# A change to a kernel

A Trainium2 kernel in Tile. Each change is traced through the code before it is run; then its result is given, and at the end why.

## The inputs

From the reference program:

~~~python
D_MODEL = 1024
BATCH = 1
SEQ = 512
DEPTH = 2
N_A = DEPTH // 2
N_B = DEPTH - N_A
EPS = 1e-6
D_FF = ((8 * D_MODEL + 3 * 256 - 1) // (3 * 256)) * 256
SSM_EXPAND = 2
D_INNER = SSM_EXPAND * D_MODEL
SSM_HEADDIM = 64
SSM_HEADS = D_INNER // SSM_HEADDIM
SSM_STATE = 128
SSM_GROUPS = 4
SSM_HPG = SSM_HEADS // SSM_GROUPS
CONV_W = 4
SSD_CHUNK = 256
D_XBC = D_INNER + 2 * SSM_GROUPS * SSM_STATE
D_SSM_IN = D_INNER + D_XBC + SSM_HEADS
NSA_HEADS = 16
NSA_KV_HEADS = 4
NSA_GROUP = NSA_HEADS // NSA_KV_HEADS
NSA_HEAD_DIM = 64
CMP_BLOCK = 32
CMP_STRIDE = 16
CMP_HIDDEN = 256
SEL_BLOCK = 64
N_SEL = 16
WINDOW = 512
Q_BLOCK = 128
N_BRANCH = 3
D_NSA_Q = NSA_HEADS * NSA_HEAD_DIM + NSA_HEADS * N_BRANCH
D_KV = 6 * NSA_KV_HEADS * NSA_HEAD_DIM
ROPE_THETA = 500000.0
ROT_DIMS = NSA_HEAD_DIM // 4
DEPTH_2 = 1
CHUNK = 64
GDN_HEADS = 4
GDN_HEAD_DIM = 128
GDN_WIDTH = GDN_HEADS * GDN_HEAD_DIM
GDN_CONV = 4
SB_HEADS = 8
SB_HEAD_DIM = 64
SB_WIDTH = SB_HEADS * SB_HEAD_DIM
def setup_inputs(seed=0):
    out = dict(first_inputs(seed))
    for name, value in second_inputs(seed + 1).items():
        if name != "x":
            out[name + "_2"] = value
    return out
def setup_inputs(seed=0):
    import zlib
    import numpy as np
    out = dict(_drawn_inputs(seed))
    spreads = {}
    factors = {'cmp_pos_k': 6.69,
     'norm_mix_pre_2': 4.022,
     'gdn_norm_w_2': 59.022,
     'norm_mix_post_2': 19.195,
     'norm_ffn_pre_2': 54.252,
     'norm_ffn_post_2': 103.796}
    for name, (base, spread) in spreads.items():
        noise = np.random.default_rng([zlib.crc32(name.encode()), seed]).standard_normal(out[name].shape)
        drawn = base * np.exp(spread * noise) if base else spread * noise
        out[name] = __import__('jax').numpy.asarray(drawn.astype(out[name].dtype))
    for name, factor in factors.items():
        out[name] = (out[name] * factor).astype(out[name].dtype)
    return out
~~~

## The kernel

This version passes the check below. Parts that the changes do not touch are left out, as marked.

~~~python
import math
from contextlib import ExitStack
from itertools import chain, islice
import numpy as np
import concourse.bass as bass
import concourse.tile as tile
from concourse import mybir
F32 = mybir.dt.float32
FR = mybir.dt.float32r
I32 = mybir.dt.int32
AF = mybir.ActivationFunctionType
ALU = mybir.AluOpType
AX = mybir.AxisListType
PSUM = bass.MemoryType.PSUM
NEG = -1.0e30
# ... lines 16 to 28 left out
def layout(i):
# ... lines 30 to 98 left out
    cm = np.where(16 * np.arange(32)[None, :] + 31 <= t[:, None], 0.0, NEG).astype(np.float32)
# ... lines 100 to 102 left out
    gm = [np.where(q < r, NEG, 0.0), np.where(q >= r, -NEG, 0.0), np.eye(64)[p % 64]]
# ... lines 104 to 111 left out
    d["k_sb"] = np.stack([p[:, None] > p[None, :], p[None, :] > p[:, None],
                          np.where(p[None, :] <= p[:, None], NEG, 0.0)], axis=1).astype(np.float32)
    d["k_qs"] = np.where(np.arange(32) < 2, 128.0 ** -0.5, 1.0).astype(np.float32)[:, None]
    d["k_ident"] = np.eye(128, dtype=np.float32)
    d["k_mask"] = np.where(p[None, :] < p[:, None], NEG, 0.0).astype(np.float32)
    d["k_sel"] = np.concatenate([np.eye(32)] * 2).astype(np.float32)
    return d
class Kern:
    def __init__(self, ctx, tc, A):
# ... lines 121 to 158 left out
        nc.scalar.activation(out=ct[:, 0], in_=self.cs, func=AF.Tanh, scale=0.5)
# ... lines 160 to 169 left out
    def touch(self, t):
        c = t[(slice(None),) + (0,) * (len(t.shape) - 2) + (slice(0, 1),)]
        if t.dtype == FR:
            self.nc.vector.tensor_tensor(out=c, in0=self.ones[:, 0:1], in1=self.ones[:, 0:1], op=ALU.subtract)
# ... lines 174 to 195 left out
    def wload(self, src, n=1024, eng=None):
# ... lines 197 to 200 left out
        (eng or nc.vector).tensor_tensor(out=t[:, 1, 0:n], in0=raw, in1=t[:, 0, 0:n], op=ALU.subtract)
        self.tick()
        return t
    def split(self, h, l, src):
        self.nc.scalar.activation(out=h, in_=src, func=AF.Copy)
        self.nc.vector.tensor_tensor(out=l, in0=src, in1=h, op=ALU.subtract)
# ... lines 207 to 211 left out
    def rsqrt(self, out, ss, mult, alloc=None):
# ... lines 213 to 231 left out
    def dot(self, w, out):
        self.nc.vector.scalar_tensor_tensor(out=w, in0=w, scalar=1.0, in1=self.cs, op0=ALU.mult, op1=ALU.mult,
                                            accum_out=out)
# ... lines 235 to 243 left out
    def shift_scale(self, sh_src, sc_src, bsh, bsc, norm, name):
        nc = self.nc
        T = self.const.tile([128, 8], F32, name="T" + name)
        G = self.const.tile([128, 8], F32, name="G" + name)
# ... lines 248 to 253 left out
    def start(self, weights):
# ... lines 255 to 259 left out
        G = self.const.tile([128, 8], F32, name="Gm0")
        T = self.const.tile([128, 8], F32, name="Tm0")
        tiles, done = [], []
        for kt in range(8):
# ... lines 264 to 277 left out
            nc.scalar.activation(out=v, in_=ps, func=AF.Identity, scale=G[:, k], bias=T[:, k])
# ... lines 279 to 327 left out
    def neg_rstd(self, src, mult, k):
# ... lines 329 to 332 left out
        for h in range(2):
            nc.scalar.activation(out=self.junk[k], in_=src[:, 512 * h:512 * h + 512], func=AF.Square,
                                 scale=math.sqrt(mult * big), accum_out=ss[:, h:h + 1])
# ... lines 336 to 343 left out
    def norm_T(self, i, sets):
        nc = self.nc
        tk = slice(128 * i, 128 * i + 128)
        for q in range(2):
# ... lines 348 to 352 left out
            for G, T, hT in sets:
                v = self.t2.tile([128, 4, 128], F32, name="v", tag="t2")
                for k in range(4):
                    kt = 4 * q + k
                    if T is None:
                        nc.scalar.activation(out=v[:, k], in_=ps[:, k], func=AF.Copy, scale=G[:, kt:kt + 1])
                    else:
                        nc.scalar.activation(out=v[:, k], in_=ps[:, k], func=AF.Identity,
                                             scale=G[:, kt:kt + 1], bias=T[:, kt:kt + 1])
# ... lines 362 to 444 left out
    def mamba(self, hT, first, gc, after):
        nc, A, tc = self.nc, self.A, self.tc
        with ExitStack() as es:
# ... lines 448 to 462 left out
            nc.scalar.activation(out=ea, in_=ea, func=AF.Exp)
# ... lines 464 to 472 left out
            nc.scalar.activation(out=e, in_=pd, func=AF.Abs, bias=hp[:, 0:1])
            nc.scalar.activation(out=e, in_=e, func=AF.Exp, scale=-1.0)
# ... lines 475 to 478 left out
            def decays():
# ... lines 480 to 492 left out
                nc.vector.tensor_tensor(out=acsR[32:64], in0=acs, in1=acsR[0:32], op=ALU.subtract)
# ... lines 494 to 507 left out
                nc.scalar.activation(out=tdt, in_=tdt, func=AF.Exp)
                nc.vector.tensor_tensor(out=tdt, in0=tdt, in1=dtok[:, 0:2], op=ALU.mult)
            nx = [0]
            def conv(ps, f, out):
# ... lines 512 to 515 left out
                nc.scalar.activation(out=acc, in_=ps, func=AF.Identity, scale=cw[:, f, 3:4], bias=cb_[:, f:f + 1])
# ... lines 517 to 529 left out
            def tiles(g, ts):
# ... lines 531 to 533 left out
                for t in ts:
# ... lines 535 to 546 left out
                    else:
                        th = self.t2.tile([128, 512], F32, name="cth", tag="t2")
                        nc.scalar.activation(out=th, in_=ps, func=AF.Tanh, scale=0.5)
# ... lines 550 to 552 left out
            def ssd(g):
# ... lines 554 to 595 left out
                def decayed(j):
                    M = []
                    for q in range(2):
# ... lines 599 to 607 left out
                        for c in range(2):
                            nc.scalar.activation(out=mb[:, c, 1], in_=pb[:, 256 * c + 128:256 * c + 256], func=AF.Exp,
                                                 bias=ntok[:, 2 * c, h:h + 1])
                        ce = two.tile([128, 256], F32, name="ce", tag="ce")
                        nc.scalar.activation(out=ce, in_=pb[:, 256:512], func=AF.Exp)
                        nc.scalar.activation(out=mb[:, :, 0::2], in_=mb[:, :, 0::2], func=AF.Exp)
# ... lines 614 to 621 left out
                for j in range(4):
# ... lines 623 to 625 left out
                    py = self.psC.tile([128, 512], F32, name="py", tag="c")
                    vs = [slice(128 * j + 64 * q, 128 * j + 64 * q + 64) for q in range(2)]
                    for c in range(2):
                        o = 256 * c
                        for q in range(2):
                            nc.tensor.matmul(py[64 * q:64 * q + 64, o:o + 256], lhsT=xdt[:, 2 * c, vs[q]],
                                             rhs=M[q][0][:, c, 0:256], start=True, stop=False)
                        for q in range(2):
                            nc.tensor.matmul(py[64 * q:64 * q + 64, o + 128:o + 256], lhsT=xdt[:, 2 * c + 1, vs[q]],
                                             rhs=M[q][0][:, c, 256:384], start=False, stop=(c == 0))
                    for q in range(2):
                        nc.tensor.matmul(py[64 * q:64 * q + 64, 256:512], lhsT=st[:, vs[q]], rhs=M[q][1],
                                         start=False, stop=True)
                    f = 4 * g + j
                    yv = two.tile([128, 512], F32, name="yv", tag="yv")
                    nc.vector.scalar_tensor_tensor(out=yv, in0=xs[j], scalar=dcol[:, f:f + 1], in1=py,
                                                   op0=ALU.mult, op1=ALU.add)
                    nc.vector.tensor_tensor(out=zs[j], in0=yv, in1=zs[j], op=ALU.mult)
                    if sqs is None:
                        sqs = one.tile([128, 512], F32, name="sqs", tag="sqs")
                        nc.scalar.activation(out=sqs, in_=zs[j], func=AF.Square)
                    else:
                        sq = two.tile([128, 512], F32, name="sq", tag="yv")
                        nc.scalar.activation(out=sq, in_=zs[j], func=AF.Square)
                        nc.vector.tensor_tensor(out=sqs, in0=sq, in1=sqs, op=ALU.add)
                    gh, gl = gT[j // 2][:, 0, j % 2], gT[j // 2][:, 1, j % 2]
                    nc.scalar.activation(out=gh, in_=zs[j], func=AF.Copy, scale=ncol[:, f:f + 1])
                    nc.vector.scalar_tensor_tensor(out=gl, in0=zs[j], scalar=ncol[:, f:f + 1],
                                                   in1=gh, op0=ALU.mult, op1=ALU.subtract)
                    if j < 3:
                        yield
                ps = self.psB.tile([128, 512], F32, name="px", tag="at")
                for i in range(4):
                    nc.tensor.matmul(ps[:, i:i + 1], lhsT=sqs[:, 128 * i:128 * i + 128], rhs=self.ones[:, 0:1],
                                     start=True, stop=True)
                rg = self.sm.tile([128, 4], F32, name="rg", tag="rg")
                self.rsqrt(rg, ps[:, 0:4], 0.25 / 512)
                nc.vector.tensor_scalar(out=rg, in0=rg, scalar1=0.5, scalar2=None, op0=ALU.mult)
                done[g] = gT, rg
                yield
            def output(g):
                gT, rg = done.pop(g)
                ws = [self.wload(A["ssm_out"][4 * g + j]) for j in range(4)]
                gp = None
                if g == 3:
                    self.load_x()
                    self.flush()
                    gp = self.rows(gc)
                yield from self.out_steps(gT, ws, 4, self.sink(ysum, g == 0, g == 3,
                                                               lambda i: (self.post(i, ysum[i], gp), after(i)),
                                                               rstd=rg))
            PAT = ((2, 1, 1, 1, 1, 2), (2, 3, 2, 2, 2, 2), (2, 3, 2, 2, 2, 2), (2, 3, 1, 1, 1, 0))
            for _ in tiles(0, range(6)):
                pass
            for g in range(4):
                dense = chain(output(g - 1) if g else (), tiles(g, range(6, 10)), tiles(g + 1, range(6)) if g < 3 else ())
                for n, _ in zip(PAT[g], ssd(g)):
                    for _ in islice(dense, n):
                        pass
                for _ in dense:
                    pass
            for _ in output(3):
                pass
    def proj_tok(self, hT, srcs, evac):
        ws = [self.wload(s, eng=self.nc.gpsimd) for s in srcs]
        for i in range(4):
            tk = slice(128 * i, 128 * i + 128)
            ps = self.psA.tile([128, 512], F32, name="ptok", tag="mm")[:, 0:256]
            for kt in range(8):
                h, w = hT[kt // 2][:, :, i, kt % 2], ws[kt // 4]
                a = slice((kt % 4) * 256, (kt % 4) * 256 + 256)
                self.mm3(ps, h[:, 0], h[:, 1], w[:, 0, a], w[:, 1, a], kt == 0, kt == 7)
            evac(i, ps)
    def spill_x(self):
        self.xd = self.dp.tile([512, 1024], F32, name="xd", tag="xd")
        for i in range(4):
            self.nc.sync.dma_start(out=self.xd[128 * i:128 * i + 128], in_=self.x[i])
    def nsa(self, hkv, query_input, gc, after):
        nc, A, tc = self.nc, self.A, self.tc
        with ExitStack() as es:
            P = lambda name, bufs: es.enter_context(tc.tile_pool(name=name, bufs=bufs))
            one, two, three, pp, pq = P("n1", 1), P("n2", 2), P("n3", 2), P("npp", 2), P("npt", 3)
            mrow = one.tile([128, 512], F32, name="mrow")
            nc.gpsimd.memset(mrow, 0.0)
            pm = self.psB.tile([128, 512], F32, name="pm", tag="at")
            nc.tensor.transpose(pm[:, 0:128], self.maskR.bitcast(F32), self.ident)
            nc.vector.tensor_copy(mrow[:, 384:512], pm[:, 0:128])
            ENG = [nc.gpsimd, nc.gpsimd, nc.gpsimd, nc.gpsimd]
            rope = one.tile([128, 2, 4, 8], F32, name="rope")
            nc.sync.dma_start(out=rope, in_=A["k_rope"])
            cmR = one.tile([128, 4, 32], FR, name="cmR")
            tmp = self.t2.tile([128, 512], F32, name="cmt", tag="t2")
            nc.sync.dma_start(out=tmp[:, 0:128], in_=A["k_cmask"].rearrange("p a b -> p (a b)"))
            nc.scalar.activation(out=cmR, in_=tmp[:, 0:128], func=AF.Copy)
            kcT = one.tile([128, 4, 2, 32], F32, name="kcT")
            vcr = one.tile([128, 4, 64], F32, name="vcr")
            vbd = one.tile([128, 4, 64], F32, name="vbd")
            nc.gpsimd.memset(kcT, 0.0)
            nc.gpsimd.memset(vcr, 0.0)
            nc.gpsimd.memset(vbd, 0.0)
            t2xs = []
            for z in range(2):
                t2x = self.s8.tile([128, 4, 512], F32, name="kc2", tag="s8")
                t2xs.append(t2x)
                nc.vector.memset(t2x[64:128, :, 511:512], 0.0)
                for m, ps in enumerate(self.proj_halves(hkv, [(A["w_kvT"][2 * z + m], 128) for m in range(2)])):
                    for e in range(2):
                        r = slice(64 * e, 64 * e + 64)
                        nc.scalar.activation(out=t2x[0:64, 2 * m + e], in_=ps[r], func=AF.Copy)
                        nc.vector.tensor_copy(t2x[64:128, 2 * m + e, 0:511], ps[r, 1:512])
            for z, nm in enumerate("kv"):
                t2x = t2xs[z]
                pe = two.tile([128, 16], F32, name="pe", tag="pe")
                w2 = self.t2.tile([128, 2, 64], F32, name="w2", tag="t2")
                nc.sync.dma_start(out=pe, in_=A["pe_" + nm])
                nc.sync.dma_start(out=w2, in_=A["w2_" + nm])
                ph = [self.psB.tile([128, 512], F32, name=f"ph{m}", tag="at") for m in range(2)]
                pa = self.t2.tile([128, 256], F32, name="pa", tag="t2")
                for j in range(16):
                    if j % 4 == 0:
                        w1 = self.raw(A["w1_" + nm][j // 4])
                    wj = w1[:, 256 * (j % 4):256 * (j % 4) + 256]
                    for m in range(2):
                        nc.tensor.matmul(ph[m][:, 0:124], lhsT=wj[:, 128 * m:128 * m + 128],
                                         rhs=t2x[:, :, 2 * j:2 * j + 481:16], start=(j == 0), stop=(j == 15))
                    if j == 0:
                        nc.vector.tensor_scalar(out=pa, in0=wj, scalar1=pe[:, 0:1], scalar2=None, op0=ALU.mult)
                    else:
                        nc.vector.scalar_tensor_tensor(out=pa, in0=wj, scalar=pe[:, j:j + 1], in1=pa,
                                                       op0=ALU.mult, op1=ALU.add)
                hid = self.t2.tile([128, 2, 124], F32, name="hid", tag="t2")
                pb = self.psB.tile([128, 512], F32, name="pbias", tag="at")
                for m in range(2):
                    nc.tensor.matmul(pb[:, m:m + 1], lhsT=pa[:, 128 * m:128 * m + 128], rhs=self.ones[:, 0:1],
                                     start=True, stop=True)
                bias = two.tile([128, 2], F32, name="bias", tag="bias")
                nc.vector.tensor_copy(bias, pb[:, 0:2])
                for m in range(2):
                    u = self.t2.tile([128, 124], F32, name="u", tag="t2")
                    th = self.t2.tile([128, 124], F32, name="th", tag="t2")
                    nc.vector.tensor_scalar(out=u, in0=ph[m][:, 0:124], scalar1=bias[:, m:m + 1], scalar2=0.5,
                                            op0=ALU.add, op1=ALU.mult)
                    nc.scalar.activation(out=th, in_=u, func=AF.Tanh)
                    nc.vector.scalar_tensor_tensor(out=hid[:, m], in0=th, scalar=1.0, in1=u,
                                                   op0=ALU.add, op1=ALU.mult)
                pc = self.psB.tile([128, 512], F32, name="pc", tag="at")
                if z == 0:
                    for m in range(2):
                        nc.tensor.matmul(pc[0:64, 0:124], lhsT=w2[:, m], rhs=hid[:, m], start=(m == 0), stop=(m == 1))
                    v = pc[0:64, 0:124].rearrange("p (h n) -> p h n", h=4)
                    nc.scalar.activation(out=kcT[0:64, :, 0, 0:31], in_=v, func=AF.Copy)
                    nc.vector.tensor_copy(kcT[64:128, :, 1, 0:31], v)
                else:
                    for g in range(4):
                        for m in range(2):
                            nc.tensor.matmul(pc[0:31, 64 * g:64 * g + 64], lhsT=hid[:, m, 31 * g:31 * g + 31],
                                             rhs=w2[:, m], start=(m == 0), stop=(m == 1))
                    for r in range(4):
                        nc.vector.tensor_copy(vcr[32 * r:32 * r + 31], pc[0:31, 0:256])
            hq = query_input()
            def rot(t):
                x1, x2 = t[:, :, :, 0:8], t[:, :, :, 8:16]
                cs, sn = [rope[:, k].unsqueeze(2).to_broadcast([128, 4, 4, 8]) for k in range(2)]
                tb = self.t2.tile([128, 4, 4, 4, 8], F32, name="rt", tag="t2")
                tt = [tb[:, k] for k in range(4)]
                for o, a, b in ((0, x1, cs), (1, x2, sn), (2, x2, cs), (3, x1, sn)):
                    nc.vector.tensor_tensor(out=tt[o], in0=a, in1=b, op=ALU.mult)
                nc.vector.tensor_tensor(out=x1, in0=tt[0], in1=tt[1], op=ALU.subtract)
                nc.vector.tensor_tensor(out=x2, in0=tt[2], in1=tt[3], op=ALU.add)
            def transp(dst, src, i, pool):
# ... lines 796 to 801 left out
            for b in range(2):
# ... lines 803 to 807 left out
                for i in range(4):
# ... lines 809 to 811 left out
                    nc.vector.tensor_tensor(out=sl, in0=src, in1=sh, op=ALU.subtract)
# ... lines 813 to 819 left out
            pg = self.psA.tile([128, 512], F32, name="pg", tag="mm")[0:48]
            self.proj_T(hq, w, pg, 48)
            gt = self.t2.tile([128, 512], F32, name="gt", tag="t2")[0:48]
            nc.scalar.activation(out=gt, in_=pg, func=AF.Tanh, scale=0.5)
            ps = self.psA.tile([128, 4, 128], F32, name="pgt", tag="mm")
            for i in range(4):
                nc.tensor.transpose(ps[:, i, 0:48], gt[:, 128 * i:128 * i + 128], self.ident[0:48, 0:48])
            gate = one.tile([128, 4, 48], F32, name="gate")
            nc.vector.tensor_scalar(out=gate, in0=ps[:, :, 0:48], scalar1=1.0, scalar2=0.5, op0=ALU.add, op1=ALU.mult)
            def cmp_p(g, qu):
                pss = self.psA.tile([128, 4, 4, 32], F32, name="psc", tag="mm")
                nc.tensor.matmul(pss, lhsT=self.identR, rhs=cmR.unsqueeze(2).to_broadcast([128, 4, 4, 32]),
                                 start=True, stop=False)
                for i in range(4):
                    for p in range(2):
                        nc.tensor.matmul(pss[:, i, 2 * p:2 * p + 2], lhsT=qu[p][:, 128 * i:128 * i + 128],
                                         rhs=kcT[:, g], start=False, stop=(i == 3 and p == 1))
                sm = lambda nm: self.sm.tile([128, 16], F32, name=nm, tag=nm)
                mx, sc = sm("cmx"), sm("csc")
                m4 = mx.rearrange("p (i j) -> p i j", i=4)
                nc.vector.tensor_reduce(out=m4, in_=pss[:, :, :, 0:31], axis=AX.X, op=ALU.max)
                nc.vector.tensor_scalar(out=mx, in0=mx, scalar1=-1.0e29, scalar2=None, op0=ALU.max)
                pc = self.t2.tile([128, 16, 32], F32, name="pcm", tag="t2")
                nc.gpsimd.memset(pc, 0.0)
                p3 = pc[:, :, 0:31]
                nc.vector.tensor_tensor(out=pc.rearrange("p (i j) n -> p i j n", i=4)[:, :, :, 0:31],
                                        in0=pss[:, :, :, 0:31],
                                        in1=m4.unsqueeze(3).to_broadcast([128, 4, 4, 31]), op=ALU.subtract)
                nc.scalar.activation(out=p3, in_=p3, func=AF.Exp)
                nc.vector.tensor_reduce(out=sc, in_=p3, axis=AX.X, op=ALU.add)
                nc.vector.tensor_scalar(out=sc, in0=sc, scalar1=1.0e-30, scalar2=None, op0=ALU.max)
                nc.vector.reciprocal(sc, sc)
                gv = gate.rearrange("p i (h b) -> p i h b", b=3)[:, :, 4 * g:4 * g + 4]
                nc.vector.tensor_tensor(out=sc.rearrange("p (i j) -> p i j", i=4),
                                        in0=sc.rearrange("p (i j) -> p i j", i=4), in1=gv[:, :, :, 0], op=ALU.mult)
                nc.vector.tensor_tensor(out=p3, in0=p3, in1=sc.unsqueeze(2).to_broadcast([128, 16, 31]), op=ALU.mult)
                ps = self.psA.tile([128, 512], F32, name="pct", tag="mm")
                for i in range(4):
                    nc.tensor.transpose(ps[:, 128 * i:128 * i + 128],
                                        pc[:, 4 * i:4 * i + 4].rearrange("p j n -> p (j n)"), self.ident)
                pcT = three.tile([128, 512], F32, name="pcT", tag="pcT")
                nc.scalar.activation(out=pcT, in_=ps, func=AF.Copy)
                return pcT
            def load_q(g):
                qt = one.tile([128, 4, 4, 64], F32, name="qtok", tag="ktok")
                self.proj_tok(hq, [A["w_q"][2 * g + j] for j in range(2)],
                              lambda i, ps: nc.scalar.activation(out=qt[:, i], in_=ps, func=AF.Copy, scale=0.125))
                qu = [self.t2.tile([128, 512], F32, name="qu", tag="t2") for p in range(2)]
                for p in range(2):
                    ps = self.psA.tile([128, 512], F32, name="pqu", tag="mm")
                    for i in range(4):
                        nc.tensor.transpose(ps[:, 128 * i:128 * i + 128],
                                            qt[:, i, 2 * p:2 * p + 2].rearrange("p h d -> p (h d)"), self.ident)
                    nc.vector.tensor_copy(qu[p], ps)
                rot(qt)
                qs = self.s8.tile([128, 4, 512], FR, name="qs", tag="s8")
                for i in range(4):
                    t = self.t2.tile([128, 4, 128], FR, name="qhl", tag="t2")
                    nc.scalar.activation(out=t[:, :, 0:64], in_=qt[:, i], func=AF.Copy)
                    nc.vector.tensor_tensor(out=t[:, :, 64:128], in0=qt[:, i], in1=t[:, :, 0:64], op=ALU.subtract)
                    transp(qs, t, i, (self.psA, "mm") if g else (self.psC, "c"))
                return cmp_p(g, qu), qs
            RO, BANKS = (0, 512, 128, 768), ((3,), (0, 2), (1,))
            KO = (0, 512, 896, 1152)
            def attend(g, pcT, qs):
                gv = gate.rearrange("p i (h b) -> p b i h", b=3)[:, :, :, 4 * g:4 * g + 4]
                oT = self.s8.tile([128, 2, 2, 512], FR, name="oT", tag="s8")
                for r in range(4):
                    nc.gpsimd.tensor_copy(vbd[32 * r:32 * r + 32, r], vcr[32 * r:32 * r + 32, g])
                def scores(j, b):
                    pr = pp.tile([128, 1280], F32, name="pr", tag="pr")
                    mx, su = [self.sm.tile([128, 4], F32, name=nm, tag=nm) for nm in ("amx", "asu")]
                    for rows in BANKS:
                        ps = self.psB.tile([128, 512], F32, name="pss", tag="at")
                        for i in rows:
                            n, o = 128 * i + 128, RO[i] - RO[rows[0]]
                            ls = qs[:, j, 128 * i:128 * i + 128]
                            for z in range(2):
                                nc.tensor.matmul(ps[:, o:o + n], lhsT=ls, rhs=kT[b][z][:, g, 0:n],
                                                 start=(z == 0), stop=(z == 1))
# ... lines 900 to 907 stand in the diff
                            ENG[i].tensor_scalar(out=p, in0=p, scalar1=su[:, i:i + 1], scalar2=gv[:, 1 + b, i, j:j + 1],
                                                 op0=ALU.mult, op1=ALU.mult)
                    return pr
                def turn(pr):
                    pT = pq.tile([128, 1280], F32, name="pT", tag="pT")
                    for kts in ((0,), (1,), (2, 3)):
                        ps = self.psC.tile([128, 512], F32, name="ppt", tag="c")
                        k0 = KO[kts[0]]
                        for kt in kts:
                            for i in range(kt, 4):
                                c, r = KO[kt] - k0 + 128 * (i - kt), RO[i] + 128 * kt
                                nc.tensor.transpose(ps[:, c:c + 128], pr[:, r:r + 128], self.ident)
                        w = sum(512 - 128 * kt for kt in kts)
                        nc.scalar.activation(out=pT[:, k0:k0 + w], in_=ps[:, 0:w], func=AF.Copy)
                    return pT
                def values(p, b, pTs, po):
                    if b == 0:
                        nc.tensor.matmul(po, lhsT=vbd[:, 2 * p:2 * p + 2].rearrange("p e d -> p (e d)"), rhs=pcT,
                                         start=True, stop=False)
                    for kt in range(4):
                        for e in range(2):
                            nc.tensor.matmul(po[64 * e:64 * e + 64, 128 * kt:512],
                                             lhsT=V[b][:, kt, 64 * g:64 * g + 64], rhs=pTs[e][:, KO[kt]:KO[kt] + 512 - 128 * kt],
                                             start=False, stop=(b == 1 and kt == 3))
                    if b == 1:
                        self.split(oT[:, 0, p], oT[:, 1, p], po)
                todo = [(p, b, e) for p in range(2) for b in range(2) for e in range(2)]
                prs, pTs, pos = [], [], []
                for n in range(len(todo) + 2):
                    if n < len(todo):
                        p, b, e = todo[n]
                        prs.append(scores(2 * p + e, b))
                    if 0 < n <= len(todo):
                        pTs.append(turn(prs[n - 1]))
                    if n >= 3 and n % 2:
                        p, b, _ = todo[n - 3]
                        if b == 0:
                            pos.append(self.psD.tile([128, 512], F32, name="po", tag="o"))
                        values(p, b, pTs[n - 3:n - 1], pos[-1])
                return oT
            ysum = None
            qn = [load_q(0)]
            oTs = []
            for g in range(4):
                oTs.append(attend(g, *qn[g]))
                for n in ((1, 2), (3,), (), ())[g]:
                    qn.append(load_q(n))
                if g % 2:
                    if ysum is None:
                        ysum = self.new_y()
                    ws = [self.wload(A["w_o"][4 * (g // 2) + k]) for k in range(4)]
                    if g == 3:
                        self.load_x(self.xd)
                        self.flush()
                        gp = self.rows(gc)
                    self.out_chunk(oTs, ws, 4, self.sink(ysum, g == 1, g == 3,
                                                         lambda i: (self.post(i, ysum[i], gp), after(i))))
                    oTs = []
    def selector(self, pool, name="sel"):
        sel = pool.tile([64, 32], FR, name=name)
        t = self.t2.tile([128, 512], F32, name="seltmp", tag="t2")
        self.nc.sync.dma_start(out=t[0:64, 0:32], in_=self.A["k_sel"])
        self.nc.scalar.activation(out=sel, in_=t[0:64, 0:32], func=AF.Copy)
        return sel
    def rows_hl(self, out, src):
        self.nc.scalar.activation(out=out[0:32], in_=src, func=AF.Copy)
        self.nc.vector.tensor_tensor(out=out[32:64], in0=src, in1=out[0:32], op=ALU.subtract)
    def mix2(self, hT, gc, after):
        nc, A, tc = self.nc, self.A, self.tc
        with ExitStack() as outer:
            self.psum(3, 2)
            ya = self.gdn_sc(hT)
            self.psum(2, 2, 1)
            yb = self.stick(hT)
            self.psum(5)
            pool = outer.enter_context(tc.tile_pool(name="mg", bufs=1))
            tp = outer.enter_context(tc.tile_pool(name="mt", bufs=3))
            ys = (ya[0], yb, ya[1])
            mT = [pool.tile([128, 2, 2, 512], FR, name=f"mT{k}") for k in range(4)]
            for mp in range(4):
                wb = [self.wload(A["w_br"][b, mp]) for b in range(3)]
                for z in range(2):
                    m = 2 * mp + z
                    acc = tp.tile([128, 512], F32, name="macc", tag="macc")
                    for b in range(3):
# ... lines 993 to 996 left out
                        nc.scalar.activation(out=th, in_=pg, func=AF.Tanh, scale=0.5)
# ... lines 998 to 1015 left out
    def gdn_sc(self, hT):
        nc, A, tc = self.nc, self.A, self.tc
        with ExitStack() as es:
# ... lines 1019 to 1023 left out
            for o in (0, 128):
                nc.scalar.activation(out=sel2[:, :, o:o + 64], in_=sel2[:, :, o:o + 64], func=AF.Copy, scale=0.0)
# ... lines 1026 to 1041 left out
            nc.scalar.activation(out=ea, in_=ea, func=AF.Exp)
# ... lines 1043 to 1055 left out
            nc.scalar.activation(out=e, in_=pd[0:32], func=AF.Abs, bias=hp[:, 0:1])
            nc.scalar.activation(out=e, in_=e, func=AF.Exp, scale=-1.0)
            nc.vector.tensor_scalar(out=rl, in0=pd[0:32], scalar1=hp[:, 0:1], scalar2=0.0, op0=ALU.add, op1=ALU.max)
            nc.scalar.activation(out=row[32:64], in_=pd[32:64], func=AF.Tanh, scale=0.5)
# ... lines 1060 to 1065 left out
            def decays():
# ... lines 1067 to 1075 left out
                nc.scalar.activation(out=row[64:96], in_=g, func=AF.Exp)
                g3 = g.rearrange("p (c t) -> p c t", t=64)
                d3 = T2("gd").rearrange("p (c t) -> p c t", t=64)
                nc.vector.tensor_tensor(out=d3, in0=g3[:, :, 63:64].to_broadcast([32, 8, 64]), in1=g3, op=ALU.subtract)
                nc.scalar.activation(out=row[96:128], in_=d3.rearrange("p c t -> p (c t)"), func=AF.Exp)
# ... lines 1081 to 1099 left out
            def project(pr):
                H = heads[pr]
                ssq = self.psC.tile([128, 512], F32, name="ssq", tag="c")[0:32]
                for n in range(6):
# ... lines 1104 to 1118 left out
                    nc.scalar.activation(out=acc, in_=ps, func=AF.Copy, scale=cw[:, t, 3:4])
# ... lines 1120 to 1129 left out
                for e in range(2):
# ... lines 1131 to 1134 left out
                    nc.scalar.activation(out=th, in_=ps, func=AF.Tanh, scale=0.5)
# ... lines 1136 to 1148 left out
            def short(j):
# ... lines 1150 to 1163 left out
                nc.scalar.activation(out=acc, in_=xq[:, 3:515], func=AF.Copy, scale=sw[:, j, 2:3])
# ... lines 1165 to 1189 left out
    def gdn_pair(self, pr, H, W, y, one, two, three, R, sel, sel2, km, kb, kmR, col, beg, glast, gR, eR, nw):
# ... lines 1191 to 1203 left out
        for z in range(2):
# ... lines 1205 to 1212 left out
            nc.vector.tensor_tensor(out=t, in0=ps, in1=bc(0), op=ALU.subtract)
            nc.scalar.activation(out=t, in_=t, func=AF.Exp, scale=1.0 - 2.0 * z)
# ... lines 1215 to 1234 left out
        for lv in range(6):
# ... lines 1236 to 1240 left out
            if lv == 0:
# ... lines 1242 to 1244 left out
                nc.vector.tensor_tensor(out=flat(X), in0=idt, in1=t, op=ALU.subtract)
                pt = bank("pet")
                each(pt, E, None)
                nc.vector.tensor_tensor(out=flat(XT), in0=idt, in1=flat(pt), op=ALU.subtract)
# ... lines 1249 to 1255 left out
            if lv < 5:
# ... lines 1257 to 1259 left out
                nc.vector.tensor_tensor(out=XT, in0=XT, in1=pt, op=ALU.subtract)
                nc.vector.tensor_tensor(out=X, in0=X, in1=px, op=ALU.subtract)
                wide(Xb, X)
            else:
                for p in range(2):
                    nc.vector.tensor_tensor(out=Xb[par(p), :, :, p], in0=XT[par(p)], in1=pt[par(p)], op=ALU.subtract)
# ... lines 1266 to 1289 left out
        for c in range(8):
            i, p = c // 2, c % 2
            tk = slice(64 * c, 64 * c + 64)
            for e in range(2):
# ... lines 1294 to 1296 left out
                else:
# ... lines 1298 to 1300 left out
                    nc.vector.tensor_tensor(out=vn, in0=u[e][par(p), i], in1=pv[par(p)], op=ALU.subtract)
# ... lines 1302 to 1317 left out
                if p:
                    jk = one.tile([128, 128], F32, name="gjk", tag="gjk")
                    nc.scalar.activation(out=jk, in_=ot[e][:, i], func=AF.Square, accum_out=ss[:, e, i:i + 1])
# ... lines 1321 to 1334 left out
    def stick(self, hT):
        nc, A, tc = self.nc, self.A, self.tc
        with ExitStack() as es:
# ... lines 1338 to 1358 left out
            def load(pr):
# ... lines 1360 to 1365 left out
                for e in range(2):
# ... lines 1367 to 1370 left out
                    nc.vector.tensor_tensor(out=ks[o], in0=pk[r], in1=ks[r], op=ALU.subtract)
                    nc.scalar.activation(out=qs[r], in_=pq[r], func=AF.Copy, scale=0.125)
                    nc.vector.scalar_tensor_tensor(out=ql[r], in0=pq[r], scalar=0.125, in1=qs[r],
                                                   op0=ALU.mult, op1=ALU.subtract)
                    nc.scalar.activation(out=qs[o], in_=pq[r], func=AF.Copy, scale=0.125)
# ... lines 1376 to 1378 left out
            for pr in range(4):
                po = self.psD.tile([128, 512], F32, name="po", tag="o")
                for e in range(2):
                    ks, qs, ql, r = st[e]
                    hl, att = {}, {}
                    for ui, (q0, segs) in enumerate(units):
# ... lines 1385 to 1395 left out
                        nc.scalar.activation(out=ls, in_=ls, func=AF.Exp, scale=-1.0)
                        nc.scalar.activation(out=ls, in_=ls, func=AF.Ln, bias=1.0)
                        nc.vector.scalar_tensor_tensor(out=ls, in0=pz, scalar=0.0, in1=ls,
                                                       op0=ALU.min, op1=ALU.subtract)
                        lm = two.tile([128, 512], F32, name="lm", tag="lm")[:, 0:n]
                        nc.vector.tensor_tensor(out=lm, in0=ls, in1=pz, op=ALU.subtract)
# ... lines 1402 to 1426 left out
                        nc.scalar.activation(out=ls, in_=ls, func=AF.Exp)
# ... lines 1428 to 1475 left out
def build(tc, A, phases=(0, 1, 2)):
    with ExitStack() as ctx:
# ... lines 1478 to 1511 left out
        for l in phases:
# ... lines 1513 to 1521 left out
            if l == 1:
                G, T = nxt_m1 or mods(1, 0, 0, "m1")
# ... lines 1524 to 1574 left out
~~~

## The check

Each version is built for the chip and then run in the instruction-level simulator with its race detector on. The run must end, and the outputs must be finite and agree with the reference within bounds. A version can fail by a data race, a semaphore race, a deadlock, NaN or inf, wrong values, a read of memory that it has not written, or a refusal by the build. The simulator fills memory that was never written with NaN and refuses most reads of bytes that still belong to an earlier tile. Tile gives a tile its slot at its first write; tiles of one tag take their slots in the order in which the code first writes them, while other ready work may be reordered; a deadlock over slots is found when the kernel is built.

## Change 1, to the kernel above

~~~diff
--- before.py
+++ after.py
@@ -900,8 +900,8 @@
                         for i in rows:
                             n, o = 128 * i + 128, RO[i] - RO[rows[0]]
                             p = pr[:, RO[i]:RO[i] + n]
-                            nc.vector.tensor_tensor_reduce(out=p, in0=ps[:, o:o + n], in1=mrow[:, 512 - n:512], scale=-1.0,
-                                                           scalar=-NEG, op0=ALU.add, op1=ALU.min, accum_out=mx[:, i:i + 1])
+                            nc.vector.tensor_tensor_reduce(out=p, in0=ps[:, o:o + n], in1=mrow[:, 512 - n:512], scale=1.0,
+                                                           scalar=NEG, op0=ALU.subtract, op1=ALU.max, accum_out=mx[:, i:i + 1])
                             nc.scalar.activation(out=p, in_=p, func=AF.Exp, bias=mx[:, i:i + 1], scale=-1.0,
                                                  accum_out=su[:, i:i + 1])
                             nc.vector.reciprocal(su[:, i:i + 1], su[:, i:i + 1])
~~~

### Trace

1. The diff has one hunk, in `scores(j, b)` inside `attend`. The single `tensor_tensor_reduce` call changes four arguments: `scale` from -1.0 to 1.0, `scalar` from `-NEG` to `NEG`, `op0` from `add` to `subtract`, and `op1` from `min` to `max`. Its buffers stay the same: output slice `p` of `pr` (tag "pr"), PSUM input `ps[:, o:o + n]` (tag "at"), SBUF input `mrow[:, 512 - n:512]`, and accumulator column `mx[:, i:i + 1]`. No tag, shape, index or semaphore changes. The Exp line below, `bias=mx[:, i:i + 1], scale=-1.0`, is context and stays.

2. Legality: is there a new operand or a new PSUM access? There is one PSUM input and one SBUF input, as before, and the PSUM page of the Trainium skill allows a VectorE instruction at most one tensor input from PSUM. `subtract` and `max` are used as ALU ops elsewhere in the kernel (`op=ALU.subtract`, `op=ALU.max`). `NEG` is -1.0e30, inside the fp32 range. Nothing here points at a build refusal.

3. Ordering and bytes: for `rows = (3,)`, i = 3, n = 512, o = 0, and p is `pr[:, 512+256:1280]`, that is 768 to 1280. For `rows = (0, 2)`, i = 0 gives n = 128, o = 0, p = `pr[:, 0:128]`; i = 2 gives n = 384, o = 128, p = `pr[:, 128:512]`. For `rows = (1,)`, n = 256 and p = `pr[:, 512:768]`. The slices tile 0..1280 exactly and the write set is unchanged. Tile tracks the same reads and writes, so no race or slot cycle is added.

4. The contents of `mrow`: it is memset to 0.0, then columns 384 to 511 receive the transpose of `maskR`. The lines that fill `maskR` are left out; by its name the source is `k_mask`, which holds NEG where column < row. Transposed, entry [q, k] is NEG where q < k, so the mask is 0 on allowed keys and -1e30 on future keys of the diagonal block.

5. The old arithmetic fixes the meaning of the call. With `op0=add` and then scale -1, p = -(s + m), and the min with start 1e30 gives mx = -max(s + m). Exp then computes exp(mx - p) = exp((s + m) - max(s + m)), which is at most 1, with masked keys at exp(-1e30) = 0. This is a causal softmax, so the scale does apply after op0.

6. The new arithmetic for i = 0, partition q = 0: key 0 has m = 0, so p = s0. Keys 1 to 127 have m = -1e30, so p = s - (-1e30) = 1e30. The max from start -1e30 gives mx = 1e30. Can the unchanged Exp still be right? It computes exp(-p + mx): masked keys give exp(0) = 1, and key 0 gives exp(1e30 - s0), which overflows fp32 to inf. `accum_out=su` then holds inf.

7. Middle and last trips: for i = 2, q = 64, columns 0 to 320 of p are allowed and the rest are 1e30, so 321 entries become inf. For i = 3 and q = 127 no key is masked; mx = max s, and exp(max s - s) is at least 1 for each key, an inverted weighting that is finite only for modest spreads. Partitions 0 to 126 overflow in each of the four row blocks, for each j and b.

8. Would a reversed reading of the subtract rescue it? Elsewhere `in0=src, in1=h, op=ALU.subtract` forms the residual src - h, so the order is in0 - in1. Under the reverse order masked keys would hold -1e30 - s and mx would be an ordinary score, and exp(mx + 1e30) is inf as well. Since mx is a maximum of p, the exponent mx - p is never negative, so the overflow does not depend on the operand order. The exact contents of `maskR` matter only in that it holds some -1e30 entries, which a causal mask must.

9. Downstream: `reciprocal(su)` turns inf into 0, and the `ENG[i].tensor_scalar` multiplies p by su and the gate. The inf entries give inf * 0 = NaN in `pr`. `turn` transposes `pr` through TensorE into `pT`, and `values` sums it into `po`, then `oT` and the output projection. No printed line clamps these values.

10. Forecast: the sign flip was carried through the mask and the reduction but not the Exp, whose `scale=-1.0` and positive `mx` bias now compute exp(max - p). Inf should arise at the first `scores` call on every schedule, with NaN following into the outputs. Races, slots and the build look unaffected, so non-finite values are expected to be met first.

Verdict before the run: it produces NaN or inf (chance of passing: 2 in 100).

### Result

The version produced NaN or inf.

~~~text
NonfiniteError: dt.float32@pr_7955_set+768:[[1280, 128], [1, 512]]_acted has 56896 nonfinite elements, 86.81640625%
~~~

## Trying a fix

Steps 6, 7 and 10 found it: `pr` from +768 over 512 columns is block i = 3; 56896 is its 57408 allowed entries minus row 127's 512. A repair needs a positive mask under `subtract`, and exp(p - max): a negated `mx` and positive scale.

~~~diff
--- before.py
+++ after.py
@@ -710,5 +710,5 @@
             pm = self.psB.tile([128, 512], F32, name="pm", tag="at")
             nc.tensor.transpose(pm[:, 0:128], self.maskR.bitcast(F32), self.ident)
-            nc.vector.tensor_copy(mrow[:, 384:512], pm[:, 0:128])
+            nc.vector.tensor_scalar(out=mrow[:, 384:512], in0=pm[:, 0:128], scalar1=-1.0, scalar2=None, op0=ALU.mult)
             ENG = [nc.gpsimd, nc.gpsimd, nc.gpsimd, nc.gpsimd]
             rope = one.tile([128, 2, 4, 8], F32, name="rope")
@@ -903,5 +903,7 @@
                             nc.vector.tensor_tensor_reduce(out=p, in0=ps[:, o:o + n], in1=mrow[:, 512 - n:512], scale=1.0,
                                                            scalar=NEG, op0=ALU.subtract, op1=ALU.max, accum_out=mx[:, i:i + 1])
-                            nc.scalar.activation(out=p, in_=p, func=AF.Exp, bias=mx[:, i:i + 1], scale=-1.0,
+                            nc.vector.tensor_scalar(out=mx[:, i:i + 1], in0=mx[:, i:i + 1], scalar1=-1.0, scalar2=None,
+                                                    op0=ALU.mult)
+                            nc.scalar.activation(out=p, in_=p, func=AF.Exp, bias=mx[:, i:i + 1], scale=1.0,
                                                  accum_out=su[:, i:i + 1])
                             nc.vector.reciprocal(su[:, i:i + 1], su[:, i:i + 1])
~~~

With `mrow` at 1e30 on future keys, `subtract` leaves about -1e30 there, and `max` returns the largest allowed score. The negated `mx` makes every exponent at most 0, and masked keys give 0. No tile is added; the new instruction rewrites a column of `mx` in place, which Tile orders before the Exp. A left-out reader of `mrow` would see the other sign, but every printed reader is this call. Chance of passing: 94 in 100.

The patched version passed the check.

The run confirms the patch, with both hunks tested together; neither was tried alone, and the patched version was not run on a chip. It cures the fault and keeps all of the change: `subtract`, `max`, the scale of 1.0 and the start of `NEG` stay. It gives up no order between engines, but adds one VectorE instruction per row block between the reduction and the Exp. That no left-out line reads `mrow` was assumed, and nothing in the pass contradicts it.

## Why change 1 failed

The rule that decides the case is the code's arithmetic: the mask's sign under `op0`, the direction of the reduction, and the Exp's `scale` and `bias` must together give exp(score - max).

The lines were protected before the change because `op0=ALU.add` with `scale=-1.0` stored negated sums, and `op1=ALU.min` returned the negated maximum that the Exp's `bias` needs. A chip would be harmed too (not run): the mask and the softmax weighting are inverted whatever value the overflow takes.

The trace in hindsight. Steps 5 and 6 decided it.

Step 8 has one slip: under the reversed order "mx would be an ordinary score" should read max(-s), a negated score; the overflow on masked keys still follows.

The first result bears out two inferences. Step 4 guessed the hidden `maskR` from `k_mask`, and the count of non-finite entries fits that mask exactly. Step 8 took the operand order from other calls; the reverse would leave about 127·128/2 = 8128 non-finite entries from masked keys, so the order is in0 - in1. Step 9's NaN downstream was not reached: the check stopped at the Exp output. The patched version's pass agrees with both readings.

To carry over. When a sign or direction changes in a softmax's mask, reduction or Exp, recompute one masked and one allowed key through the mask under `op0`, the reduction and the Exp's `scale` and `bias`, since together they must give exp(score - max).
